# A change to a kernel

A Trainium2 kernel in raw Bass. Each change is traced through the code before it is run; then its result is given, and at the end why.

## The inputs

From the reference program:

~~~python
D_MODEL = 1024
BATCH = 1
SEQ = 512
DEPTH = 1
DEC_BATCH = 8
DEC_SEQ = 1
PAST_LEN = 512
PAGE_SIZE = 128
SSD_HEADS = 16
SSD_HEAD_DIM = 64
SSD_WIDTH = SSD_HEADS * SSD_HEAD_DIM
SSD_GROUPS = 2
SSD_STATE = 128
SSD_CONV = 4
SSD_CONV_DIM = SSD_WIDTH + 2 * SSD_GROUPS * SSD_STATE
SSD_CHUNK = 128
SC_WIDTH = 512
SC_CONV = 3
SB_HEADS = 8
SB_HEAD_DIM = 64
SB_WIDTH = SB_HEADS * SB_HEAD_DIM
SB_BLOCK = 128
SB_BIAS_INIT = -6.0
N_BRANCHES = 3
D_FF = 2816
EPS = 1e-6
IN_SPLITS = (N_BRANCHES * D_MODEL, SSD_WIDTH, SSD_CONV_DIM, SSD_HEADS,
             SC_WIDTH, SC_WIDTH, SC_WIDTH, SB_WIDTH, SB_WIDTH, SB_WIDTH)
IN_COLS = sum(IN_SPLITS)
kernel_name = "hybrid_ssd_shortconv_stickbreaking_macaron_step"
~~~

The reference program's inputs, by name, type and shape:

~~~text
x_prompt: float32 [1, 512, 1024]
x_sample: float32 [8, 1, 1024]
cache_sb_k: float32 [1, 40, 128, 8, 64]
cache_sb_v: float32 [1, 40, 128, 8, 64]
page_table: int32 [8, 4]
state_ssd: float32 [1, 8, 16, 64, 128]
state_ssd_conv: float32 [1, 8, 3, 1536]
state_sc_conv: float32 [1, 8, 2, 512]
ffn1_norm: float32 [1, 1024]
ffn1_w_gate: float32 [1, 1024, 2816]
ffn1_w_up: float32 [1, 1024, 2816]
ffn1_w_down: float32 [1, 2816, 1024]
mix_norm: float32 [1, 1024]
w_in: float32 [1, 1024, 8720]
gate_bias: float32 [1, 3072]
ssd_conv_w: float32 [1, 4, 1536]
ssd_conv_b: float32 [1, 1536]
ssd_dt_bias: float32 [1, 16]
ssd_a_log: float32 [1, 16]
ssd_d: float32 [1, 16]
ssd_norm: float32 [1, 1024]
sc_conv_w: float32 [1, 3, 512]
sb_q_norm: float32 [1, 64]
sb_k_norm: float32 [1, 64]
sb_logit_bias: float32 [1, 8]
w_proj_a: float32 [1, 1024, 1024]
w_proj_b: float32 [1, 512, 1024]
w_proj_c: float32 [1, 512, 1024]
w_out: float32 [1, 1024, 1024]
ffn2_norm: float32 [1, 1024]
ffn2_w_gate: float32 [1, 1024, 2816]
ffn2_w_up: float32 [1, 1024, 2816]
ffn2_w_down: float32 [1, 2816, 1024]
~~~

## The kernel

This version passes the check below. Parts that the changes do not touch are left out, as marked.

~~~python
from contextlib import ExitStack
import concourse.bass as bass
from concourse import mybir
F32 = mybir.dt.float32
F32R = mybir.dt.float32r
I32 = mybir.dt.int32
ALU = mybir.AluOpType
ACT = mybir.ActivationFunctionType
AX_X = mybir.AxisListType.X
ds = bass.ds
P = 128
D = 1024
NP = 512
NS = 8
T = NP + NS
HALF = T // 2
DT = D // P
D_FF = 2816
FT = D_FF // P
EPS = 1e-6
HD = 64
SB_HEADS = 8
SB_T = SB_HEADS * HD // P
PAGES = 4
SSD_HEADS = 16
SSD_T = SSD_HEADS * HD // P
GROUPS = 2
GT = SSD_T // GROUPS
CH = NP // P
XBC_T = SSD_T + 2 * GROUPS
SC_T = 4
# ... lines 32 to 36 left out
COL_SCC = COL_SCB + SC_T * P
COL_SCX = COL_SCC + SC_T * P
COL_Q = COL_SCX + SC_T * P
COL_K = COL_Q + SB_T * P
COL_V = COL_K + SB_T * P
KMAX = 8
STAGES = 4
# ... lines 44 to 50 stand in the diff
GATE_SLOTS = 4
SLOTS = 4
# ... lines 53 to 56 left out
U_GATE, O_GATE = U_ATT + 8 * SB_T, O_ATT + 8 * SB_T
U_SSD, O_SSD = U_GATE + GATES - G_POST, O_GATE + GATES - G_POST
U_POST, O_POST = U_SSD + 3 * SC_T, O_SSD + 3 * SC_T
U_MERGE, O_MERGE = U_POST + G_POST, O_POST + G_POST
# ... lines 61 to 65 left out
SCORE_AT = [0, 512, 1024, 896]
SCORE_W = [512, 384, 256, 128]
# ... lines 68 to 71 left out
        self.sem, self.n = sem, n
    def now(self, i, k=0):
        return self.n * i + (self.n + k + 1)
    def before(self, i, k=0):
# ... lines 76 to 78 left out
        self.eng, self.sem, self.n, self.step = eng, sem, 0, 0
# ... lines 80 to 88 left out
def build(nc, ins, outs):
    ctx = ExitStack()
    with ctx:
        def sb(name, shape, dt=F32):
            return ctx.enter_context(nc.sbuf_tensor(name, shape, dt))
        def sem(name):
            return ctx.enter_context(nc.semaphore(name))
# ... lines 96 to 101 left out
        w_hi = sb("w_hi", [P, SPLITS, KMAX, P], F32R)
        w_lo = sb("w_lo", [P, SPLITS, KMAX, P], F32R)
        rstd = sb("rstd", [P, T])
        sumsq = sb("sumsq", [P, T])
        sq = sb("sq", [P, T])
        silu = sb("silu", [P, T])
        prod = sb("prod", [P, T])
        ones = sb("ones", [P, P])
        ident = sb("ident", [P, P])
        upto = sb("upto", [P, P])
        after = sb("after", [P, P])
# ... lines 113 to 115 left out
        conv_w = sb("conv_w", [P, 5, XBC_T])
# ... lines 117 to 121 left out
        eps = sb("eps", [P, 1])
        one = sb("one", [P, 1])
        table = sb("table", [1, NS * PAGES], I32)
        ps = ctx.enter_context(nc.psum_tensor("ps", [P, 8, 512], F32))
        flat = ps[:, :, :].rearrange("p b c -> p (b c)")
        def plan(at, *tenants):
            made = []
            for name, shape, dt in tenants:
                size = 4
                for n in shape[1:]:
                    size *= n
                made.append(nc.alloc_sbuf_tensor_at(name, shape, dt, offset=arena_at + at))
                at += (size + 31) // 32 * 32
            assert at <= ARENA, (tenants[0][0], at, ARENA)
            return made + [at]
        x, after_x = plan(0, ("x", [P, DT, T], F32))
        hid_hi, hid_lo, _ = plan(after_x, ("hid_hi", [P, FT, T], F32R), ("hid_lo", [P, FT, T], F32R))
# ... lines 139 to 151 stand in the diff
            ("lg", [P, 2, SCORES], F32), ("spl", [P, 2, SCORES], F32), ("strict", [P, P], F32))
        pages, q_row, qb, zd, lgd, spd, end_sample = plan(
            end_branch, ("pages", [P, SLOTS, PAGES, 512], F32), ("q_row", [SB_T * NS, P], F32),
            ("qb", [P, SB_T, NS, P], F32), ("zd", [P, PAGES, NS, SB_HEADS], F32),
            ("lgd", [P, PAGES, NS, SB_HEADS], F32), ("spd", [P, PAGES, NS, SB_HEADS], F32))
        expand, _ = plan(end_sample - 4 * 3 * 256 - 4 * NS * 512, ("expand", [SSD_HEADS, SSD_T, P], F32))
        (bt, ct, dt_tok, la_tok, cs_tok, to_end, ch_dec, cs_t, sprev, scprev, cdec, ctmp, dtda, dtda_t, xdd, bc_row,
# ... lines 159 to 181 left out
        def acc(o):
            return ps[:, 2 * (o % 2):2 * (o % 2) + 2, 0:HALF]
        def halves(ap):
            return ap.rearrange("p (a b) -> p a b", a=2)
# ... lines 186 to 188 left out
        unit_split = sem("unit_split")
        hi_ready = sem("hi_ready")
        unit_done = sem("unit_done")
        acc_read = sem("acc_read")
# ... lines 193 to 205 left out
        out_written = sem("out_written")
# ... lines 207 to 218 left out
        v_turned = signal("v_turned", 1)
        v_tok_ready = signal("v_tok_ready", 1)
# ... lines 221 to 241 left out
        taild_ready = sem("taild_ready")
        wd_raw = sem("wd_raw")
# ... lines 244 to 249 stand in the diff
        cb_ready = sem("cb_ready")
        yc_sampled = sem("yc_sampled")
# ... lines 252 to 255 left out
        prep_d = sem("prep_d")
# ... lines 257 to 259 left out
        zs_ready = sem("zs_ready")
# ... lines 261 to 277 left out
        y_ready = signal("y_ready", 2)
# ... lines 279 to 282 left out
        sample_done = signal("sample_done", 2)
        ysq_ready = sem("ysq_ready")
        ysum_ready = sem("ysum_ready")
        ysum_spread = sem("ysum_spread")
        yroot_ready = sem("yroot_ready")
        yhi_ready = sem("yhi_ready")
        yprod_ready = sem("yprod_ready")
        y_split = sem("y_split")
        gate_landed = [sem(f"gate_landed{b}") for b in range(GATE_SLOTS)]
        gate_open = sem("gate_open")
        b_done = sem("b_done")
# ... lines 294 to 305 left out
        def round_unit(u0, step, kt):
            s, r = u0 % STAGES, u0 % SPLITS
            nc.scalar.wait_ge(w_landed[s], 16 * (u0 // STAGES + 1) + 16 // STAGES * step)
            nc.scalar.wait_ge(unit_done, u0 + 1 + step)
            nc.scalar.activation(w_hi[:, r, 0:kt, :], stage[:, s, 0:kt, :], ACT.Copy).then_inc(hi_ready, 1)
        def rest_unit(u0, step, kt):
            s, r = u0 % STAGES, u0 % SPLITS
            nc.vector.wait_ge(hi_ready, u0 + 1 + step)
            nc.vector.tensor_tensor(w_lo[:, r, 0:kt, :], stage[:, s, 0:kt, :], w_hi[:, r, 0:kt, :].bitcast(F32),
                                    ALU.subtract).then_inc(unit_split, 1)
# ... lines 316 to 462 left out
        def _(act):
# ... lines 464 to 539 left out
            def pass_gate(g, step=0, first=(U_GATE, O_GATE)):
                round_unit(first[0] + g + 1, step, DT)
                keep_gate(first[1] + g, g, step)
# ... lines 543 to 556 left out
            act.wait_ge(prep_d, 2)
            nc.scalar.activation(row_l, row_s, ACT.Ln).then_inc(prep_a, 1)
            act.wait_ge(wd_raw, 1)
            nc.scalar.activation(zd[:, :, :, :], zd[:, :, :, :], ACT.Exp).then_inc(wd_ready, 1)
            pass_gate(G0_PREP + 1)
            act.wait_ge(prep_d, 3)
            nc.scalar.activation(dtda_t[:, 1, :], la_t[:, NP:T], ACT.Exp).then_inc(prep_a, 1)
            pass_gate(G0_PREP + 2)
            act.wait_ge(prep_d, 5)
            nc.scalar.activation(to_end[:, :, :], to_end[:, :, :], ACT.Exp).then_inc(prep_a, 1)
            nc.scalar.activation(ch_dec[:, :, :], flat[:, 7 * 512:7 * 512 + CH * SSD_HEADS].rearrange(
                "p (c h) -> p c h", c=CH), ACT.Exp).then_inc(prep_a, 1)
# ... lines 569 to 583 stand in the diff
                act.wait_ge(cs_spread.sem, cs_spread.now(0, h - 2))
                nc.scalar.activation(head_cs[e], cs_t[:, 0:NP], ACT.Copy, scale=ident[0:SSD_HEADS, h:h + 1]
                                     ).then_inc(head_cs_ready.sem, 1)
            def decays(t, e):
                act.wait_ge(seg_ready.sem, seg_ready.now(0, 2 * t + e))
                nc.scalar.activation(csc[:, e, :], ps[:, (6, 4)[e], :], ACT.Exp).then_inc(ecs_ready.sem, 1)
                nc.scalar.activation(gbuf[:, e, :], gbuf[:, e, :], ACT.Exp).then_inc(decay_ready.sem, 1)
            silus(0)
            act.wait_ge(prep_d, 7)
            for e in range(2):
                pick(0, e)
# ... lines 595 to 619 stand in the diff
                slot = n % GATE_SLOTS
                act.wait_ge(gate_landed[slot], 16 * (n // GATE_SLOTS + 1))
                nc.scalar.activation(gates[:, slot, :], gates[:, slot, :], ACT.Sigmoid, bias=gate_b[:, column:column + 1]
                                     ).then_inc(gate_open, 1)
            for c in range(DT):
# ... lines 625 to 644 stand in the diff
                open_gate(2 * DT + c)
                act.wait_ge(merged, c + 1)
                nc.scalar.activation(m_hi[:, c, :], (prod, silu)[c % 2][:, :], ACT.Copy).then_inc(m_hi_ready, 1)
            for c in range(DT):
                round_unit(U_OUT + c + 1, 0, DT)
# ... lines 650 to 654 left out
        def _(dve):
            link = Chain(dve, dve_step)
            dve.sem_inc(unit_split, STAGES)
# ... lines 658 to 726 left out
            with dve.Fori(0, SB_T) as t:
# ... lines 728 to 760 left out
                take(0, halves(qr[:, :]))
                dve.wait_ge(kv_written, 32 * t + 32)
                take(1, halves(kr[:, :]))
                take(2, halves(vr[:, :]))
                for k, (raw, hat, inv) in enumerate(((qr, qh, sq), (kr, kh, prod))):
                    dve.wait_ge(qk_root.sem, qk_root.now(t, k))
                    nc.vector.scalar_tensor_tensor(hat[:, :], raw[:, :], qk_g[:, k:k + 1], inv[:, :], ALU.mult,
# ... lines 768 to 776 stand in the diff
                softplus(0)
# ... lines 778 to 783 stand in the diff
                scaled(xb[:, ds(3 * t, 1), 3:3 + T].rearrange("p o (a b) -> p (o a) b", a=2), O_ATT + 5
                       ).then_inc(acc_read, 1)
                bias_z(1)
                mask_weights(0)
                rest_unit(U_ATT + 7, up, DT)
                softplus(1)
                wait_unit(dve, U_ATT + 6, up)
                scaled(xb[:, ds(3 * t + 1, 1), 3:3 + T].rearrange("p o (a b) -> p (o a) b", a=2), O_ATT + 6
                       ).then_inc(acc_read, 1)
# ... lines 793 to 796 left out
                scaled(xb[:, ds(3 * t + 2, 1), 3:3 + T].rearrange("p o (a b) -> p (o a) b", a=2), O_ATT + 7
                       ).then_inc(acc_read, 1)
                dve.wait_ge(pv_done.sem, pv_done.now(t, 1))
                nc.vector.tensor_copy(yc[:, ds(t, 1), 0:NP], ps[:, 7:8, :]).then_inc(yc_ready.sem, 1)
            link.end(SB_T)
            dve.wait_ge(q_turned, 1)
            nc.vector.tensor_copy(q_row[:, :], ps[0:SB_T * NS, 4, 0:P]).then_inc(q_row_ready, 1)
            dve.wait_ge(qk_normed.sem, qk_normed.now(SB_T - 1, 1))
# ... lines 805 to 812 stand in the diff
                    dve.wait_ge(kq_ready.sem, kq_ready.now(i, b))
                    nc.vector.tensor_reduce(zd[:, :, ds(SLOTS * i + b, 1), :].rearrange("p g o h -> p (g o) h"),
                                            pages[:, b, :, :].rearrange("p g (h d) -> p g h d", d=HD), AX_X, ALU.add
# ... lines 816 to 821 left out
            R = SSD_HEADS
            nc.vector.tensor_scalar(dt_t[:, :], dt_t[:, :], ssd_rows[:, 0:1], None, ALU.add).then_inc(prep_d, 1)
# ... lines 824 to 844 left out
            nc.vector.tensor_scalar(la_t[:, :], dt_t[:, :], ssd_rows[:, 1:2], -1.0, ALU.mult, ALU.mult
                                    ).then_inc(prep_d, 1)
# ... lines 847 to 850 left out
            nc.vector.tensor_copy(la_tok[:, :, :], ps[:, 5, 0:CH * R].rearrange(tok, c=CH)).then_inc(prep_d, 1)
# ... lines 852 to 854 left out
            nc.vector.tensor_tensor(to_end[:, :, :], ps[:, 7, 0:CH * R].rearrange(tok, c=CH), cs_tok[:, :, :],
                                    ALU.subtract).then_inc(prep_d, 1)
            pass_gate(G0_PREP + 3)
            dve.wait_ge(prep_p, 3)
# ... lines 859 to 877 stand in the diff
            link(nc.vector.tensor_tensor(cdec[:, :, :], sprev[:, :, 0, :], tap(0), ALU.mult))
            for src, k in ((sprev[:, :, 1, :], 1), (sprev[:, :, 2, :], 2), (xb[:, :, 3 + NP:3 + T], 3)):
# ... lines 880 to 886 stand in the diff
            tile_conv(0)
            dve.wait_ge(prep_a, 11)
            link(nc.vector.tensor_tensor(xdd[:, :, :], cdec[:, 0:SSD_T, :], dtda[:, :, 0, :], ALU.mult))
            dve.wait_ge(bc_turned, 1)
            nc.vector.tensor_copy(bc_row[:, :], ps[0:2 * GROUPS * NS, 4, 0:P]).then_inc(bc_row_ready, 1)
            with dve.Fori(0, NS // SLOTS) as i:
# ... lines 893 to 898 left out
            for e in range(2):
                rows = slice(HD * e, HD * e + HD)
                nc.vector.tensor_copy(yc[rows, :, NP:T], pvd[rows, e]).then_inc(yc_sampled, 1)
# ... lines 902 to 905 left out
            for g in range(GROUPS):
                dve.wait_ge(cb_made, g + 1)
                chunks = "p (c l) -> p c l"
                nc.vector.tensor_tensor(cb[:, g, :].rearrange(chunks, c=CH), ps[:, 6 + g, :].rearrange(chunks, c=CH),
                                        upto[:, :].unsqueeze(1).broadcast_to([P, CH, P]), ALU.mult
# ... lines 911 to 916 stand in the diff
                                        ps[:, 4, :].rearrange("p (c h d) -> p c h d", c=CH, h=2),
                                        dt_tok[:, :, 2 * t:2 * t + 2].unsqueeze(3).broadcast_to([P, CH, 2, HD]),
                                        ALU.mult).then_inc(xd_ready.sem, 1)
            def tile_states(t):
# ... lines 921 to 923 left out
                last = nc.vector.tensor_copy(hin[:, 1, :], ps[:, 5, 0:P])
                for c in range(1, CH):
                    link(last)
                    for e in range(2):
                        cols = slice(HD * e, HD * e + HD)
                        last = nc.vector.scalar_tensor_tensor(
# ... lines 930 to 932 left out
            def head_seg(t, e):
                h = 2 * t + e
                dve.wait_ge(cs_spread.sem, cs_spread.now(0, h))
                for c in range(CH):
                    last = nc.vector.tensor_scalar(gbuf[:, e, P * c:P * c + P], ps[:, (6, 4)[e], P * c:P * c + P],
# ... lines 938 to 943 left out
            def tile_y(t):
                x_t = xs[t % 2]
                dve.wait_ge(y_summed.sem, y_summed.now(0, t))
                link(nc.vector.scalar_tensor_tensor(x_t, x_t, ssd_cols[:, 0, t:t + 1], ps[:, 7, :], ALU.mult, ALU.add))
                nc.vector.tensor_tensor(zs[:, t, 0:NP], zs[:, t, 0:NP], x_t, ALU.mult).then_inc(y_ready.sem, 1)
            def sample_outer(t):
                if t % GT == 0:
                    dve.wait_ge(bc_landed, 32 * (t // GT + 1))
                nc.vector.tensor_tensor(stmp[:, :, :], bb[:, :, :],
                                        xdd[:, t, :].unsqueeze(2).broadcast_to([P, NS, P]), ALU.mult
                                        ).then_inc(outer_ready.sem, 1)
            def sample_y(t):
                dve.wait_ge(state_ready.sem, state_ready.now(0, t))
                link(nc.vector.tensor_tensor(stmp[:, :, :], state[:, t % 2, :, :], cbb[:, :, :], ALU.mult))
                link(nc.vector.tensor_reduce(ydec[:, :], stmp[:, :, :], AX_X, ALU.add))
                link(nc.vector.scalar_tensor_tensor(ydec[:, :], cdec[:, t, :], ssd_cols[:, 0, t:t + 1], ydec[:, :],
                                                    ALU.mult, ALU.add))
                nc.vector.tensor_tensor(zs[:, t, NP:T], zs[:, t, NP:T], ydec[:, :], ALU.mult
                                        ).then_inc(sample_done.sem, 1)
            def sc_unit(it, j):
                u, o = U_SSD + 3 * it + j, O_SSD + 3 * it + j
                wait_unit(dve, u)
                if j == 0:
                    scaled(halves(silu[:, :]), o).then_inc(acc_read, 1)
                    wait_output(dve, o)
                    link(nc.vector.tensor_tensor(silu[:, :], silu[:, :], rstd[:, :], ALU.mult))
                elif j == 1:
                    nc.vector.tensor_tensor(halves(scx[:, 2:2 + T]), acc(o), halves(silu[:, :]), ALU.mult
                                            ).then_inc(acc_read, 1)
                    wait_output(dve, o)
                    nc.vector.tensor_copy(sctail[:, it, :], scx[:, NP:2 + T]).then_inc(sc_tail_copied, 1)
                    link(nc.vector.tensor_scalar(prod[:, 0:NP], scx[:, 0:NP], sc_w[:, 0, it:it + 1], None, ALU.mult))
                    for n in range(1, 3):
                        link(nc.vector.scalar_tensor_tensor(prod[:, 0:NP], scx[:, n:n + NP], sc_w[:, n, it:it + 1],
                                                            prod[:, 0:NP], ALU.mult, ALU.add))
                    link(nc.vector.tensor_scalar(prod[:, NP:T], scx[:, 2 + NP:2 + T], sc_w[:, 2, it:it + 1], None,
                                                 ALU.mult))
                    for n in range(2):
                        link(nc.vector.scalar_tensor_tensor(prod[:, NP:T], scprev[:, it, n, :],
                                                            sc_w[:, n, it:it + 1], prod[:, NP:T], ALU.mult, ALU.add))
                    link(nc.vector.tensor_tensor(prod[:, :], prod[:, :], rstd[:, :], ALU.mult))
                else:
                    nc.vector.tensor_tensor(halves(yb[:, it, :]), acc(o), halves(prod[:, :]), ALU.mult
                                            ).then_inc(acc_read, 1)
            for t in range(SSD_T):
                it = t // 2
                u = U_SSD + 3 * it
# ... lines 991 to 1009 stand in the diff
                                        y_hi[:, first:first + tiles, :].bitcast(F32), ALU.subtract).then_inc(y_split, 1)
            post = (U_POST - (GATES - G_POST), O_POST - (GATES - G_POST))
            pass_gate(GATES - 2, first=post)
# ... lines 1013 to 1018 left out
            for c in range(DT):
                rest_unit(U_MERGE + c + 1, 0, DT)
                for n, (done, dst) in enumerate(((b_done, part[:, c, :]), (unit_done, silu[:, :]))):
                    dve.wait_ge(gate_open, 2 * c + n + 1)
                    dve.wait_ge(done, c + 1 if n == 0 else SPLITS + U_MERGE + c + 1)
                    nc.vector.tensor_tensor(halves(dst), acc(O_MERGE + n), halves(gates[:, (2 * c + n) % GATE_SLOTS, :]),
# ... lines 1025 to 1040 stand in the diff
                rest_unit(U_MERGE_A + c + 1, 0, DT)
                dve.wait_ge(gate_open, 2 * DT + c + 1)
# ... lines 1043 to 1045 left out
                nc.vector.tensor_tensor(halves(total[:, :]), acc(O_MERGE_A + c),
                                        halves(gates[:, (2 * DT + c) % GATE_SLOTS, :]), ALU.mult).then_inc(acc_read, 1)
# ... lines 1048 to 1062 left out
        def _(pool):
# ... lines 1064 to 1096 left out
            nc.gpsimd.affine_select(out=e2, in_=e2, compare_op=ALU.is_ge, fill=0.0, base=HD - 1,
                                    pattern=[[-1, SSD_T * P]], channel_multiplier=HD).then_inc(expand_set, 1)
            def state_ap(dram, t):
                return dram[0, :, 2 * t:2 * t + 2].rearrange("b e p n -> (e p) b n")
            def load_state(t):
                k = t % 2
                if t >= 2:
                    pool.wait_ge(state_written[k], 16 * (t // 2))
                    pool.wait_ge(sample_done.sem, sample_done.now(0, t - 2))
                pool.dma_start(state[:, k, :, :], state_ap(ins["state_ssd"], t)).then_inc(state_landed[k], 16)
            def load_bc(g):
                for k, dst in enumerate((bb, cbb)):
                    rows = bc_kept[(GROUPS * k + g) * NS:(GROUPS * k + g + 1) * NS, :]
                    pool.dma_start(dst[:, :, :].rearrange("p b n -> p (b n)"),
# ... lines 1111 to 1122 stand in the diff
                    load_bc(1)
                pool.wait_ge(xd_ready.sem, xd_ready.now(0, t))
                pool.wait_ge(states_ready.sem, states_ready.now(0, t - 1))
                nc.gpsimd.tensor_tensor(xde[:, :, :].rearrange("p c (h d) -> p c h d", h=2),
                                        xd[:, :, :].rearrange("p c (h d) -> p c h d", h=2),
                                        to_end[:, :, 2 * t:2 * t + 2].unsqueeze(3).broadcast_to([P, CH, 2, HD]),
                                        ALU.mult).then_inc(xde_ready.sem, 1)
                for e in range(2):
                    pool.wait_ge(ecs_ready.sem, ecs_ready.now(0, 2 * t + e))
                    nc.gpsimd.tensor_tensor(csc[:, e, :], csc[:, e, :], ct[:, t // GT, :], ALU.mult
                                            ).then_inc(csc_ready.sem, 1)
                pool.wait_ge(hin_ready.sem, hin_ready.now(0, t))
                pool.dma_start(outs["ssd_p"][:, P * t:P * t + P], hin[:, CH, :]).then_inc(hfin_written[0], 16)
                if t < SSD_T - 1:
                    load_state(t + 1)
                k = t % 2
                pool.wait_ge(state_landed[k], 16 * (t // 2 + 1))
                link(nc.gpsimd.tensor_tensor(state[:, k, :, :], state[:, k, :, :],
                                             dtda[:, t, 1, :].unsqueeze(2).broadcast_to([P, NS, P]), ALU.mult))
                pool.wait_ge(outer_ready.sem, outer_ready.now(0, t))
                nc.gpsimd.tensor_tensor(state[:, k, :, :], state[:, k, :, :], stmp[:, :, :], ALU.add
# ... lines 1144 to 1149 stand in the diff
            def load_back(n):
                c = n // 2 if n < 2 * DT else n - 2 * DT
                g = (1 + n % 2) * DT + c if n < 2 * DT else c
                slot = n % GATE_SLOTS
                if n >= GATE_SLOTS:
                    wait_output(pool, O_MERGE + n - GATE_SLOTS)
                pool.dma_start(gates[:, slot, :], gates_kept[:, g, :]).then_inc(gate_landed[slot], 16)
            pool.wait_ge(y_split, 2)
# ... lines 1158 to 1175 stand in the diff
        @block.tensor
        def _(pe):
            def stats(n):
                pe.wait_ge(sumsq_ready, DT * (n + 1))
                for h in range(2):
                    mm = nc.tensor.matmul(ps[:, 4 + h, 0:HALF], ones[:, :], sumsq[:, h * HALF:(h + 1) * HALF],
                                          start=True, stop=True)
                mm.then_inc(stats_ready, 1)
# ... lines 1184 to 1200 left out
            with pe.Fori(0, SB_T) as t:
                def unit(j):
                    multiply_unit(U_ATT + j, 8 * t, O_ATT + j, 8 * t, DT, xg)
# ... lines 1204 to 1213 left out
                def scores(e):
                    pe.wait_ge(qk_normed.sem, qk_normed.now(t, 1))
                    if e:
                        pe.wait_ge(tail_taken.sem, tail_taken.now(t, 0))
                    rows = slice(HD * e, HD * e + HD)
                    for j in range(CH):
                        mm = nc.tensor.matmul(flat[:, 2048 + SCORE_AT[j]:2048 + SCORE_AT[j] + SCORE_W[j]],
                                              kh[rows, P * j:P * j + P], qh[rows, P * j:NP], start=True, stop=True)
                    mm.then_inc(scored.sem, 1)
                def tails(e):
                    pe.wait_ge(sp_ready.sem, sp_ready.now(t, e))
                    for j in range(CH):
                        at = SCORE_AT[j]
                        mm = nc.tensor.matmul(flat[:, 2048 + at:2048 + at + SCORE_W[j]], after[:, :],
                                              spl[:, e, at:at + SCORE_W[j]], start=True, stop=j == CH - 1)
                        for later in range(j + 1, CH):
                            skip = P * (later - j)
                            mm = nc.tensor.matmul(flat[:, 2048 + at + skip:2048 + at + SCORE_W[j]], ones[:, :],
                                                  spl[:, e, SCORE_AT[later]:SCORE_AT[later] + SCORE_W[later]],
                                                  start=False, stop=later == CH - 1)
                    mm.then_inc(tail_summed.sem, 1)
                def values(e):
                    pe.wait_ge(w_ready.sem, w_ready.now(t, e))
                    pe.wait_ge(v_tok_ready.sem, v_tok_ready.now(t))
                    cols = slice(HD * e, HD * e + HD)
                    for j in range(CH):
                        mm = nc.tensor.matmul(ps[cols, 7, P * j:NP], v_tok[:, j, cols],
                                              zb[:, e, SCORE_AT[j]:SCORE_AT[j] + SCORE_W[j]],
                                              start=j == 0, stop=j == CH - 1)
                    mm.then_inc(pv_done.sem, 1)
                unit(0)
                unit(1)
# ... lines 1246 to 1264 stand in the diff
            def gate(g, step=0, first=(U_GATE, O_GATE)):
                multiply_unit(first[0] + g, step, first[1] + g, step, DT, xg)
            nc.tensor.transpose(ps[0:SB_T * NS, 4, 0:P], qdec[:, :, :].rearrange("p t b -> p (t b)"), ident[:, :]
                                ).then_inc(q_turned, 1)
            for g in range(G_PRE):
                gate(g)
# ... lines 1271 to 1276 left out
            for g in range(PAGES):
                for later in range(g, PAGES):
                    mm = nc.tensor.matmul(ps[:, 6, W8 * g:W8 * g + W8], (after if later == g else ones)[:, :],
# ... lines 1280 to 1282 left out
            R = SSD_HEADS
            gate(G0_PREP + 1)
            pe.wait_ge(prep_d, 3)
            for c in range(CH):
                for bank, src in ((4, dt_t), (5, la_t)):
                    mm = nc.tensor.transpose(ps[:, bank, R * c:R * c + R], src[:, P * c:P * c + P], ident[0:R, 0:R])
# ... lines 1289 to 1294 left out
            nc.tensor.matmul(ps[:, 7, 0:CH * R], ones[:, :], lt, start=True, stop=True).then_inc(prep_p, 1)
            gate(G0_PREP + 3)
            pe.wait_ge(prep_d, 5)
# ... lines 1298 to 1301 left out
            for t in range(SSD_T):
                mm = nc.tensor.matmul(ps[:, 5, 2 * NS * t:2 * NS * t + 2 * NS], expand[:, t, :],
                                      dtda_t[:, :, :].rearrange("p k b -> p (k b)"), start=True, stop=True)
            mm.then_inc(prep_p, 1)
            pe.wait_ge(prep_d, 7)
# ... lines 1307 to 1313 stand in the diff
                for b in range(SLOTS):
                    gate(G0_V + b, SLOTS * i)
                    pe.wait_ge(page_landed[b], 64 * i + 64 * (NS // SLOTS + 1))
                    for t in range(SB_T):
                        for g in range(PAGES):
                            mm = nc.tensor.matmul(ps[:, 7, ds(i * (2 * SB_T * SLOTS) + 2 * (SB_T * b + t), 2)],
# ... lines 1320 to 1322 left out
                    mm.then_inc(pvd_done.sem, 1)
            for g in range(GROUPS):
                for c in range(CH):
                    mm = nc.tensor.transpose(ps[:, 4 + g, P * c:P * c + P], bt[:, g, P * c:P * c + P], ident[:, :])
                mm.then_inc(b_turned, 1)
            pe.wait_ge(yc_sampled, 2)
            for g in range(GROUPS):
                for c in range(CH):
                    cols = slice(P * c, P * c + P)
                    mm = nc.tensor.matmul(ps[:, 6 + g, cols], bt[:, g, cols], ct[:, g, cols], start=True, stop=True)
# ... lines 1333 to 1335 left out
            for t in range(SSD_T):
# ... lines 1337 to 1352 left out
                for c in range(CH):
                    mm = nc.tensor.matmul(ps[:, 5, P * c:P * c + P], b_tok[:, t // GT, c, :], xde[:, c, :], start=True,
# ... lines 1355 to 1358 left out
                for e in range(2):
                    pe.wait_ge(g_ready.sem, g_ready.now(0, 2 * t + e))
                    pe.wait_ge(csc_ready.sem, csc_ready.now(0, 2 * t + e))
                    if e == 0:
                        pe.wait_ge(hin_ready.sem, hin_ready.now(0, t))
                        pe.wait_ge(y_ready.sem, y_ready.now(0, t - 1))
                    rows = slice(HD * e, HD * e + HD)
                    for c in range(CH):
                        cols = slice(P * c, P * c + P)
                        nc.tensor.matmul(ps[rows, 7, cols], xd[:, c, rows], gbuf[:, e, cols], start=True, stop=False)
                        mm = nc.tensor.matmul(ps[rows, 7, cols], hin[:, c, rows], csc[:, e, cols], start=False,
                                              stop=True)
# ... lines 1371 to 1400 stand in the diff
                    multiply_unit(U_MERGE_A + c, 2 * i, O_MERGE_A + c, 2 * i, DT,
                                  lambda k: (y_hi[:, k, :], y_lo[:, k, :]))
            pe.wait_ge(m_ready, DT)
            with pe.Fori(0, 2) as i:
# ... lines 1405 to 1458 left out
~~~

## The check

Each version is built for the chip and then run in the instruction-level simulator with its race detector on. The run must end, and the outputs must be finite and agree with the reference within bounds. A version can fail by a data race, a semaphore race, a deadlock, NaN or inf, wrong values, a read of memory that it has not written, or a refusal by the build. The simulator fills memory that was never written with NaN and refuses most reads of bytes that still belong to an earlier tile.

## Change 1, to the kernel above

~~~diff
--- before.py
+++ after.py
@@ -44,7 +44,7 @@
 SPLITS = 2
 DOWN_K = [(0, 8), (8, 7), (15, 7)]
 GATES = 3 * DT
-G_PRE, G_K, G_V, G_POST = 1, NS, NS, 2
+G_PRE, G_K, G_V, G_POST = 2, NS, NS, 2
 G_PREP = GATES - G_PRE - G_K - G_V - G_POST
 G0_PREP = G_PRE + G_K
 G0_V = G0_PREP + G_PREP
@@ -139,13 +139,13 @@
         m_hi, m_lo, y_hi, y_lo, _ = plan(ARENA - 4 * T * 48, ("m_hi", [P, DT, T], F32R), ("m_lo", [P, DT, T], F32R),
                                          ("y_hi", [P, 16, T], F32R), ("y_lo", [P, 16, T], F32R))
         part, _ = plan(ARENA - 4 * T * 40, ("part", [P, DT, T], F32))
-        gates, ysum_b, ysq_b, end_gates = plan(after_x, ("gates", [P, GATE_SLOTS, T], F32), ("ysum_b", [P, T], F32),
-                                         ("ysq_b", [P, T], F32))
+        gates, end_gates = plan(after_x, ("gates", [P, GATE_SLOTS, T], F32))
         assert end_gates <= ARENA - 4 * T * 48
         zs, yc, yb, xb, qdec, dt_t, la_t, end_branch = plan(
             0, ("zs", [P, SSD_T, T], F32), ("yc", [P, SB_T, T], F32), ("yb", [P, SC_T, T], F32),
             ("xb", [P, XBC_T, 3 + T], F32), ("qdec", [P, SB_T, NS], F32), ("dt_t", [SSD_HEADS, T], F32),
             ("la_t", [SSD_HEADS, T], F32))
+        ysq, ysum, _ = plan(4 * T * (SSD_T + SB_T + SC_T), ("ysq", [P, 2, T], F32), ("ysum", [P, GROUPS, T], F32))
         qr, kr, vr, qh, kh, v_tok, zb, lg, spl, strict, _ = plan(
             end_branch, ("qr", [P, T], F32), ("kr", [P, T], F32), ("vr", [P, T], F32), ("qh", [P, T], F32),
             ("kh", [P, T], F32), ("v_tok", [P, CH, P], F32), ("zb", [P, 2, SCORES], F32),
@@ -244,6 +244,7 @@
         wd_ready = sem("wd_ready")
         pvd_done = signal("pvd_done", SLOTS)
         expand_set = sem("expand_set")
+        bc_conved = sem("bc_conved")
         b_turned = sem("b_turned")
         b_tok_ready = sem("b_tok_ready")
         cb_made = sem("cb_made")
@@ -569,15 +570,14 @@
             pass_gate(G0_PREP + 3)
             for k in range(4):
                 part = (bt, ct)[k // 2][:, k % 2, :]
-                act.wait_ge(prep_d, 8 + k)
+                act.wait_ge(bc_conved, k + 1)
                 nc.scalar.activation(part, part, ACT.Silu).then_inc(prep_a, 1)
-            act.wait_ge(prep_d, 12)
+            act.wait_ge(prep_d, 8)
             nc.scalar.activation(cdec[:, :, :], cdec[:, :, :], ACT.Silu).then_inc(prep_a, 1)
-            pass_gate(G0_PREP + 4)
-            assert G_PREP == 5
+            nc.scalar.activation(zs[:, :, :], zs[:, :, :], ACT.Silu).then_inc(zs_ready, 1)
+            assert G_PREP == 4
             def silus(t):
                 act.wait_ge(conv_ready.sem, conv_ready.now(0, t))
-                nc.scalar.activation(zs[:, t, :], zs[:, t, :], ACT.Silu).then_inc(zs_ready, 1)
                 nc.scalar.activation(xs[t % 2], xs[t % 2], ACT.Silu).then_inc(xs_ready.sem, 1)
             def pick(t, e):
                 h = 2 * t + e
@@ -595,25 +595,42 @@
             with act.Fori(0, NS // SLOTS) as i:
                 for b in range(SLOTS):
                     pass_gate(G0_V + b, SLOTS * i)
+            def square_y(t):
+                act.wait_ge(y_ready.sem, y_ready.now(0, t))
+                act.wait_ge(sample_done.sem, sample_done.now(0, t))
+                if t >= 2:
+                    act.wait_ge(ysum_ready, t - 1)
+                nc.scalar.activation(ysq[:, t % 2, :], zs[:, t, :], ACT.Square).then_inc(ysq_ready, 1)
             for t in range(SSD_T):
                 u = U_SSD + 3 * (t // 2)
-                round_unit(u + (1, 2)[t % 2], 0, DT)
                 decays(t, 0)
                 decays(t, 1)
+                if t % 2:
+                    round_unit(u + 2, 0, DT)
                 if t < SSD_T - 1:
                     pick(t + 1, 0)
                     pick(t + 1, 1)
                     silus(t + 1)
-                if t % 2:
-                    round_unit(u + 3, 0, DT)
+                round_unit(u + (1, 3)[t % 2], 0, DT)
+                if t == GT:
+                    act.wait_ge(out_written, 64)
+                if t >= GT:
+                    for n in range(2 * (t - GT), min(2 * (t - GT) + 2, SSD_T - 1)):
+                        square_y(n)
             def split_y(first, src, n, tiles):
                 act.wait_ge(yprod_ready, n + 1)
                 nc.scalar.activation(y_hi[:, first:first + tiles, :], src, ACT.Copy).then_inc(yhi_ready, 1)
             post = (U_POST - (GATES - G_POST), O_POST - (GATES - G_POST))
             pass_gate(GATES - 2, first=post)
+            square_y(SSD_T - 1)
             split_y(8, yb[:, :, :], 0, 4)
             split_y(12, yc[:, :, :], 1, 4)
             pass_gate(GATES - 1, first=post)
+            for g in range(GROUPS):
+                act.wait_ge(ysum_spread, g + 1)
+                link(nc.scalar.activation(halves(ysum[:, g, :]), ps[:, 4 + 2 * g:6 + 2 * g, 0:HALF], ACT.Ln,
+                                          bias=eps[:, 0:1], scale=1.0 / (GT * P)))
+                nc.scalar.activation(ysum[:, g, :], ysum[:, g, :], ACT.Exp, scale=-0.5).then_inc(yroot_ready, 1)
             def open_gate(n):
                 c = n // 2 if n < 2 * DT else n - 2 * DT
                 column = (1 + n % 2) * DT + c if n < 2 * DT else c
@@ -625,20 +642,8 @@
                 round_unit(U_MERGE + c + 1, 0, DT)
                 open_gate(2 * c)
                 open_gate(2 * c + 1)
-                if c < GT:
-                    for g, t in ((0, c), (1, GT + c)):
-                        if c:
-                            act.wait_ge(ysum_ready, 2 * c - 1 + g)
-                        nc.scalar.activation((sq, ysq_b)[g][:, :], zs[:, t, :], ACT.Square).then_inc(ysq_ready, 1)
-                if c == GT:
-                    for g in range(GROUPS):
-                        dst = (sumsq, ysum_b)[g][:, :]
-                        act.wait_ge(ysum_spread, g + 1)
-                        link(nc.scalar.activation(halves(dst), ps[:, 4 + 2 * g:6 + 2 * g, 0:HALF], ACT.Ln,
-                                                  bias=eps[:, 0:1], scale=1.0 / (GT * P)))
-                        nc.scalar.activation(dst, dst, ACT.Exp, scale=-0.5).then_inc(yroot_ready, 1)
-                if c >= DT - GROUPS:
-                    g = c - (DT - GROUPS)
+                if c in (2, 4):
+                    g = c // 2 - 1
                     split_y(GT * g, zs[:, GT * g:GT * g + GT, :], 2 + g, GT)
             for c in range(DT):
                 round_unit(U_MERGE_A + c + 1, 0, DT)
@@ -768,9 +773,6 @@
                                                    ALU.mult).then_inc(qk_normed.sem, 1)
                 dve.wait_ge(qk_normed.sem, qk_normed.now(t, 0))
                 link(nc.vector.tensor_copy(qdec[:, ds(t, 1), :], qh[:, NP:T].unsqueeze(1)))
-                dve.wait_ge(v_turned.sem, v_turned.now(t))
-                nc.vector.tensor_copy(v_tok[:, :, :], ps[:, 7, :].rearrange("p (c d) -> p c d", c=CH)
-                                      ).then_inc(v_tok_ready.sem, 1)
                 take_z(0)
                 bias_z(0)
                 rest_unit(U_ATT + 5, up, DT)
@@ -778,6 +780,9 @@
                 wait_unit(dve, U_ATT + 4, up)
                 scaled(zs[:, ds(2 * t + 1, 1), :].rearrange("p o (a b) -> p (o a) b", a=2), O_ATT + 4
                        ).then_inc(acc_read, 1)
+                dve.wait_ge(v_turned.sem, v_turned.now(t))
+                nc.vector.tensor_copy(v_tok[:, :, :], ps[:, 7, :].rearrange("p (c d) -> p c d", c=CH)
+                                      ).then_inc(v_tok_ready.sem, 1)
                 take_tail(0)
                 rest_unit(U_ATT + 6, up, DT)
                 wait_unit(dve, U_ATT + 5, up)
@@ -805,8 +810,19 @@
             def pass_gate(g, step=0, first=(U_GATE, O_GATE)):
                 rest_unit(first[0] + g + 1, step, DT)
                 take_gate(first[0] + g, first[1] + g, g, step)
+            def conv(dst, t):
+                link(nc.vector.tensor_scalar(dst, xb[:, t, 0:NP], conv_w[:, 0, t:t + 1], conv_w[:, 4, t:t + 1],
+                                             ALU.mult, ALU.add))
+                for k in range(1, 4):
+                    last = nc.vector.scalar_tensor_tensor(dst, xb[:, t, k:k + NP], conv_w[:, k, t:t + 1], dst,
+                                                          ALU.mult, ALU.add)
+                    if k < 3:
+                        link(last)
+                return last
             for g in range(G_PRE):
                 pass_gate(g)
+                for k in range(GROUPS):
+                    conv((bt, ct)[g][:, k, :], SSD_T + GROUPS * g + k).then_inc(bc_conved, 1)
             with dve.Fori(0, NS // SLOTS) as i:
                 for b in range(SLOTS):
                     pass_gate(G_PRE + b, SLOTS * i)
@@ -859,19 +875,6 @@
             nc.vector.tensor_copy(cs_t[:, 0:NP], ps[0:R, 4, :]).then_inc(prep_d, 1)
             nc.vector.tensor_copy(dtda[:, :, :, :], ps[:, 5, 0:SSD_T * 2 * NS].rearrange(
                 "p (t k b) -> p t k b", t=SSD_T, k=2)).then_inc(prep_d, 1)
-            def conv(dst, t):
-                link(nc.vector.tensor_scalar(dst, xb[:, t, 0:NP], conv_w[:, 0, t:t + 1], conv_w[:, 4, t:t + 1],
-                                             ALU.mult, ALU.add))
-                for k in range(1, 4):
-                    last = nc.vector.scalar_tensor_tensor(dst, xb[:, t, k:k + NP], conv_w[:, k, t:t + 1], dst,
-                                                          ALU.mult, ALU.add)
-                    if k < 3:
-                        link(last)
-                return last
-            for k in range(2):
-                conv(bt[:, k, :], SSD_T + k).then_inc(prep_d, 1)
-            for k in range(2):
-                conv(ct[:, k, :], SSD_T + GROUPS + k).then_inc(prep_d, 1)
             dve.wait_ge(conv_in, 32)
             def tap(k):
                 return conv_w[:, k, :].unsqueeze(2).broadcast_to([P, XBC_T, NS])
@@ -880,7 +883,6 @@
                 link(nc.vector.tensor_tensor(ctmp[:, :, :], src, tap(k), ALU.mult))
                 link(nc.vector.tensor_tensor(cdec[:, :, :], cdec[:, :, :], ctmp[:, :, :], ALU.add))
             nc.vector.tensor_tensor(cdec[:, :, :], cdec[:, :, :], tap(4), ALU.add).then_inc(prep_d, 1)
-            pass_gate(G0_PREP + 4)
             def tile_conv(t):
                 dve.wait_ge(y_ready.sem, y_ready.now(0, t - 2))
                 conv(xs[t % 2], t).then_inc(conv_ready.sem, 1)
@@ -911,6 +913,7 @@
                                         ).then_inc(cb_ready, 1)
             dve.wait_ge(cb_ready, GROUPS)
             gates_stored(dve, GATES - G_POST)
+            dve.wait_ge(zs_ready, 1)
             def tile_xd(t):
                 dve.wait_ge(xs_turned.sem, xs_turned.now(0, t))
                 nc.vector.tensor_tensor(xd[:, :, :].rearrange("p c (h d) -> p c h d", h=2),
@@ -991,19 +994,25 @@
                 tile_xd(t)
                 head_seg(t, 0)
                 head_seg(t, 1)
-                rest_unit(u + (1, 2)[t % 2], 0, DT)
+                if t:
+                    tile_y(t - 1)
+                if t and t % 2 == 0:
+                    sc_unit(it - 1, 2)
                 tile_states(t)
                 head_g(t, 0)
                 head_g(t, 1)
-                sample_outer(t)
-                sc_unit(it, (0, 1)[t % 2])
+                if t % 2:
+                    rest_unit(u + 2, 0, DT)
                 if t < SSD_T - 1:
                     tile_conv(t + 1)
-                if t % 2:
-                    rest_unit(u + 3, 0, DT)
-                    sc_unit(it, 2)
-                tile_y(t)
-                sample_y(t)
+                if t:
+                    sample_y(t - 1)
+                sample_outer(t)
+                sc_unit(it, t % 2)
+                rest_unit(u + (1, 3)[t % 2], 0, DT)
+            sc_unit(SC_T - 1, 2)
+            tile_y(SSD_T - 1)
+            sample_y(SSD_T - 1)
             def low_y(first, src, n, tiles):
                 dve.wait_ge(yhi_ready, n + 1)
                 nc.vector.tensor_tensor(y_lo[:, first:first + tiles, :], src,
@@ -1025,16 +1034,15 @@
                                             ALU.mult).then_inc(acc_read, 1)
                 wait_output(dve, O_MERGE + 2 * c + 1)
                 link(nc.vector.tensor_tensor(part[:, c, :], part[:, c, :], silu[:, :], ALU.add))
-                if c >= DT - GROUPS - 1 and c < DT - 1:
-                    g = c - (DT - GROUPS - 1)
+                if c in (1, 3):
+                    g = c // 2
                     dve.wait_ge(yroot_ready, g + 1)
-                    inv = (sumsq, ysum_b)[g]
                     for t in range(GT * g, GT * g + GT):
                         last = nc.vector.scalar_tensor_tensor(zs[:, t, :], zs[:, t, :], ssd_cols[:, 1, t:t + 1],
-                                                              inv[:, :], ALU.mult, ALU.mult)
+                                                              ysum[:, g, :], ALU.mult, ALU.mult)
                     last.then_inc(yprod_ready, 1)
-                if c >= DT - GROUPS:
-                    g = c - (DT - GROUPS)
+                if c in (2, 4):
+                    g = c // 2 - 1
                     low_y(GT * g, zs[:, GT * g:GT * g + GT, :], 2 + g, GT)
             for c in range(DT):
                 total = (prod, silu)[c % 2]
@@ -1111,12 +1119,20 @@
                                    rows.rearrange("b n -> (b n)").partition_broadcast(P)).then_inc(bc_landed, 16)
             pool.wait_ge(bc_row_ready, 1)
             pool.dma_start(bc_kept, bc_row[:, :]).then_inc(bc_row_kept, 16)
+            def add_y(t):
+                total = ysum[:, t // GT, :]
+                pool.wait_ge(ysq_ready, t + 1)
+                if t % GT == 0:
+                    nc.gpsimd.tensor_copy(total, ysq[:, t % 2, :]).then_inc(ysum_ready, 1)
+                else:
+                    pool.wait_ge(ysum_ready, t)
+                    nc.gpsimd.tensor_tensor(total, total, ysq[:, t % 2, :], ALU.add).then_inc(ysum_ready, 1)
             pool.wait_ge(pvd_done.sem, pvd_done.now(NS // SLOTS - 1, SLOTS - 1))
             pool.wait_ge(bc_row_kept, 16)
             load_bc(0)
             load_state(0)
             pool.wait_ge(prep_a, 11)
-            pool.wait_ge(prep_d, 12)
+            pool.wait_ge(prep_d, 8)
             for t in range(SSD_T):
                 if t == GT:
                     pool.wait_ge(sample_done.sem, sample_done.now(0, t - 1))
@@ -1144,6 +1160,9 @@
                                         ).then_inc(state_ready.sem, 1)
                 pool.wait_ge(state_ready.sem, state_ready.now(0, t))
                 pool.dma_start(state_ap(outs["ssd_s"], t), state[:, k, :, :]).then_inc(state_written[k], 16)
+                if t >= GT:
+                    for n in range(2 * (t - GT), 2 * (t - GT) + 2):
+                        add_y(n)
             pool.wait_ge(hfin_written[0], 16 * SSD_T)
             for k in range(2):
                 pool.wait_ge(state_written[k], 16 * SC_T)
@@ -1158,18 +1177,7 @@
             gates_stored(pool, GATES)
             for n in range(GATE_SLOTS):
                 load_back(n)
-            for c in range(GT):
-                for g in range(GROUPS):
-                    total, src = (sumsq, ysum_b)[g][:, :], (sq, ysq_b)[g][:, :]
-                    pool.wait_ge(ysq_ready, 2 * c + g + 1)
-                    if c == 0:
-                        nc.gpsimd.tensor_copy(total, src).then_inc(ysum_ready, 1)
-                    else:
-                        pool.wait_ge(ysum_ready, 2 * c - 1 + g)
-                        nc.gpsimd.tensor_tensor(total, total, src, ALU.add).then_inc(ysum_ready, 1)
-                for n in range(2):
-                    load_back(GATE_SLOTS + 2 * c + n)
-            for n in range(GATE_SLOTS + 2 * GT, GATES):
+            for n in range(GATE_SLOTS, GATES):
                 load_back(n)
             pool.wait_ge(y_split, 4)
             add_squares(2)
@@ -1246,19 +1254,19 @@
                 head_sums(0, sq)
                 unit(2)
                 head_sums(1, prod)
+                unit(3)
+                scores(0)
+                unit(4)
                 wait_output(pe, O_ATT + 2, 8 * t)
                 pe.wait_ge(qk_root.sem, qk_root.now(t, 1))
                 for c in range(CH):
                     mm = nc.tensor.transpose(ps[:, 7, P * c:P * c + P], vr[:, P * c:P * c + P], ident[:, :])
                 mm.then_inc(v_turned.sem, 1)
-                unit(3)
-                scores(0)
-                unit(4)
                 tails(0)
                 unit(5)
                 scores(1)
+                unit(6)
                 values(0)
-                unit(6)
                 tails(1)
                 unit(7)
                 values(1)
@@ -1307,7 +1315,6 @@
             pe.wait_ge(prep_a, 11)
             nc.tensor.transpose(ps[0:2 * GROUPS * NS, 4, 0:P], cdec[:, SSD_T:XBC_T, :].rearrange("p t b -> p (t b)"),
                                 ident[:, :]).then_inc(bc_turned, 1)
-            gate(G0_PREP + 4)
             pe.wait_ge(wd_ready, 1)
             pe.wait_ge(prep_a, 6)
             with pe.Fori(0, NS // SLOTS) as i:
@@ -1371,30 +1378,27 @@
                 mm.then_inc(y_summed.sem, 1)
             for g in range(GATES - G_POST, GATES):
                 gate(g, first=(U_POST - (GATES - G_POST), O_POST - (GATES - G_POST)))
-            pe.wait_ge(y_split, 2)
-            for part in range(2):
-                with pe.Fori(0, 2) as i:
-                    for c in range(2):
-                        u, o = U_MERGE + 4 * part + c, O_MERGE + 8 * part + 2 * c
-                        r = u % SPLITS
-                        pe.wait_ge(unit_split, STAGES + u + 1 + 2 * i)
-                        for n in range(2):
-                            pe.wait_ge(acc_read, o + n + 1 + 4 * i)
-                            for k in range(4):
-                                for m, (wt, v) in enumerate(((w_hi, y_hi), (w_hi, y_lo), (w_lo, y_hi))):
-                                    for h in range(2):
-                                        mm = nc.tensor.matmul(acc(o + n)[:, h, :], wt[:, r, 4 * n + k, :],
-                                                              v[:, 8 + 4 * n + k, h * HALF:(h + 1) * HALF],
-                                                              start=k == 0 and m == 0, stop=k == 3 and m == 2)
-                            mm.then_inc((b_done, unit_done)[n], 1)
-                if part == 0:
-                    pe.wait_ge(ysum_ready, SSD_T)
-                    for g in range(GROUPS):
-                        for h in range(2):
-                            mm = nc.tensor.matmul(ps[:, 4 + 2 * g + h, 0:HALF], ones[:, :],
-                                                  (sumsq, ysum_b)[g][:, h * HALF:(h + 1) * HALF], start=True,
-                                                  stop=True)
-                        mm.then_inc(ysum_spread, 1)
+            pe.wait_ge(ysum_ready, SSD_T)
+            for g in range(GROUPS):
+                for h in range(2):
+                    mm = nc.tensor.matmul(ps[:, 4 + 2 * g + h, 0:HALF], ones[:, :],
+                                          ysum[:, g, h * HALF:(h + 1) * HALF], start=True, stop=True)
+                mm.then_inc(ysum_spread, 1)
+            with pe.Fori(0, DT // 2) as i:
+                for c in range(2):
+                    u, o = U_MERGE + c, O_MERGE + 2 * c
+                    r = u % SPLITS
+                    pe.wait_ge(unit_split, STAGES + u + 1 + 2 * i)
+                    for n in range(2):
+                        pe.wait_ge(y_split, n + 1)
+                        pe.wait_ge(acc_read, o + n + 1 + 4 * i)
+                        for k in range(4):
+                            for m, (wt, v) in enumerate(((w_hi, y_hi), (w_hi, y_lo), (w_lo, y_hi))):
+                                for h in range(2):
+                                    mm = nc.tensor.matmul(acc(o + n)[:, h, :], wt[:, r, 4 * n + k, :],
+                                                          v[:, 8 + 4 * n + k, h * HALF:(h + 1) * HALF],
+                                                          start=k == 0 and m == 0, stop=k == 3 and m == 2)
+                        mm.then_inc((b_done, unit_done)[n], 1)
             pe.wait_ge(y_split, 4)
             with pe.Fori(0, DT // 2) as i:
                 for c in range(2):
~~~

### Trace

1. The diff, hunk by hunk.
 - `G_PRE` 1→2, so `G_PREP` 5→4 and `G0_PREP` 9→10; `G0_V` stays 14.
 - `gates` loses `ysum_b`, `ysq_b`; new `ysq`, `ysum` at arena offset 4*T*16.
 - New semaphore `bc_conved`.
 - ACT prep: waits `bc_conved` k+1 and `prep_d` 8; one Silu over all of `zs`; one gate fewer.
 - ACT tile loop: `square_y`, reordered `round_unit`; group roots move before the merge.
 - ACT merge: squares and roots removed, `split_y` at c = 2, 4.
 - DVE attention: the `v_tok` copy from bank 7 moves later.
 - DVE: `conv` of `bt`, `ct` moves into the `G_PRE` loop; the old convs and a gate go; `zs_ready` wait added.
 - DVE tile loop: `tile_y` and `sample_y` run one tile late; `sc_unit`, `rest_unit` reordered.
 - DVE merge: `ysum` as inverse root, at c = 1, 3.
 - Pool: `add_y` in the tile loop, `prep_d` 8, simpler `load_back`.
 - PE: V transpose later, `values(0)` after `unit(6)`, one gate fewer, spread matmuls before one merge loop.

2. Gate counts. 24-2-8-8-2 = 4 = `G_PREP`, which agrees with `assert G_PREP == 4`. Prep gates 10 to 13 remain, and V starts at 14 as before. The removal of gate `G0_PREP + 4` is made on ACT, DVE and PE alike. This closes.

3. Where do `ysq` and `ysum` lie? A tile is 520*4 = 2080 bytes, so they start at 16*2080 = 33280, the start of `xb`, and end at 33280 + 8320 = 41600. An `xb` row is 523*4 = 2092 bytes, so tiles 0 to 3 are covered (4*2092 = 8368). The first write is `square_y(0)` at t = 4, after `act.wait_ge(out_written, 64)`. ACT ran `silus(4)` in iteration 3, which waits `conv_ready` for tile 4, so the convs of tiles 0 to 3 have finished, and the sample taps came before them. What `out_written` counts is left out. `part` begins at `ARENA - 83200`; the old assertion over `end_gates` = 29120 implies `ARENA` ≥ 128960, so `part` begins at 45760 or later. No overlap follows there.

4. Are the early convs ordered after the writes of `xb`? Tiles 8 and 9 are read after gate 0, tiles 10 and 11 after gate 1. Accumulators alternate over two bank pairs. Gate 0 is output 32 counted from `O_ATT` and reuses the pair of output 30; gate 1 reuses that of output 31. Outputs 29, 30 and 31 wrote `xb` tiles 9, 10 and 11 and incremented `acc_read`. If `multiply_unit` waits for the pair to be read, as the accumulator pattern requires, gate 0's result covers tiles up to 10 and gate 1's covers 11. The body of `multiply_unit` and the placement of `bt` and `ct` are left out, so neither gives a finding.

5. `prep_d` count. The four conv increments leave the sequence, and the last one, `tap(4)`, moves from 12 to 8. The ACT and Pool waits both become 8. The ACT increments of `prep_a` keep their order, so 11 still marks the `cdec` Silu. `zs_ready` reaches 1 from the single Silu, which suits `dve.wait_ge(zs_ready, 1)`. These close.

6. Attention. `v_tok` is now copied after `scaled(... O_ATT + 4)`, and PE transposes V into bank 7 after `unit(4)`. DVE waits `v_turned`; PE `values(0)` waits `v_tok_ready`, incremented before `take_tail(0)`. `tails(0)` needs `sp_ready` from `softplus(0)`, which precedes the copy in DVE order. No cycle appears.

7. Tile loop, first trip, t = 0. DVE: `tile_xd(0)`, segments, `tile_states(0)`, `head_g`, `tile_conv(1)`, `sample_outer(0)`. `tile_y(0)` and `sample_y(0)` move to trip 1. Pool trip 0: `xde`, `csc`, the `hin` store, `load_state(1)`, the state update and `add`. `load_state(1)` has t < 2 and waits for nothing from samples.

8. Trip 1. Pool calls `load_state(2)` after `hin_ready` of tile 1, and it waits `sample_done.now(0, 0)`. DVE `sample_y(0)` in trip 1 comes after `tile_states(1)`, which produces that `hin`. The Pool wait is met. Trips 2 and 3 behave alike: the samples needed are those of t-1, produced in the same DVE trip after the states.

9. Trip 4, t = GT. Each group has SSD_T // GROUPS = 4 tiles. Pool's first lines there are unchanged:
 `if t == GT: pool.wait_ge(sample_done.sem, sample_done.now(0, t - 1))`, then `load_bc(1)`, and only then the wait on `xd_ready` and the product into `xde`.
 `sample_done` is `signal("sample_done", 2)`, and `now(0, 3)` is 2*0 + (2 + 3 + 1) = 6. Is that four real samples? The same formula makes the first real increment `now(0, 0)` = 3, so a start credit of 2 is implied; 6 needs `sample_y` of tiles 0 to 3.
 At the end of DVE trip 3, only `sample_y(0)`, `sample_y(1)`, `sample_y(2)` have run, and the count is 5.

10. When does `sample_y(3)` run? In DVE trip 4, after
 `tile_xd(4)`, `head_seg(4, 0)`, `head_seg(4, 1)`, `tile_y(3)`, `sc_unit(1, 2)`, `tile_states(4)`, `head_g(4, ...)`, `tile_conv(5)`, then `sample_y(t - 1)`.
 `tile_states(4)` copies `ps[:, 5, 0:P]` into `hin[:, 1, :]`. Bank 5 is filled on PE by `nc.tensor.matmul(ps[:, 5, ...], b_tok[...], xde[:, c, :], ...)`. Pool writes `xde` and signals `xde_ready`, which PE must have before reading `xde`.

11. Could `tile_states(4)` proceed without Pool's trip 4? Its wait stands in lines left out, as does PE's wait on `xde_ready`. The data flow is printed in full, though: the states of tile 4 need the `xde` of tile 4, and Pool produces that after the `sample_done` wait. In the earlier version `sample_y(3)` closed DVE trip 3, so the wait was met in time. Now the chain is DVE `tile_states(4)` → PE states of tile 4 → Pool `xde` of tile 4 → `sample_done` 6 → DVE `sample_y(3)`, which lies behind `tile_states(4)` on the same in-order queue. The Trainium skill's page on PSUM states that VectorE and GpSimdE queues are strict FIFO, so neither engine can step past. DVE stops for ever. ACT and PE then also stop, since their next tiles need DVE.

12. Could another increment lift the count to 6? The printed increments are the one in `sample_y`; `sample_done` is otherwise only waited on, and a larger start credit would break the waits that guard reuse of `state`. Nothing printed lifts it.

13. The rest, briefly. `square_y` at t = 4 asks for tiles 0 and 1, already produced; at t = 5 tile 2 waits `ysum_ready` 1 from Pool's trip 4, and t = 7 takes only tile 6, leaving 7 to the later call. Pool's `add_y` covers 0 to 7 in order. The spread matmuls wait `ysum_ready` 8 and the roots feed c = 1 and c = 3. These would fit if trip 4 were passed. `ysum` operands are SBUF on Pool, legal since GpSimd touches no PSUM there.

14. Weighing. The cycle at tile 4 is reached on every schedule, because each link is an in-order queue or a data dependence. The hidden placement of `bt` and `ct` and the hidden meaning of `out_written` are only possible faults. The forecast is a hang in the fifth tile of the SSD loop, with Pool waiting for `sample_done` 6 while DVE waits for states that Pool has to feed.

Verdict before the run: it deadlocks (chance of passing: 3 in 100).

### Result

The version deadlocked.

~~~text
DeadlockException: Deadlock detected!
simulate(): machine quiescent with 6 timeline(s) still parked — deadlock:
  Core 0: DVE waits for PE, PE waits for PL, PL waits for DVE.
  The program has branches, so an instruction said to be still to come may never run.
  Core 0: DVE is stuck at I-3468 (EventSemaphore, just before kernel.py:927): states_ready (Sem185) is 6 and must be >= 7. PE I-7724 (Matmult, kernel.py:1361) would add 1, but comes 4 instructions after I-7720, where PE is stuck; 3 more instructions would add to it.
  Core 0: PE is stuck at I-7720 (EventSemaphore, just before kernel.py:1361): xde_ready (Sem184) is 6 and must be >= 7. PL I-4322 (TensorTensor, kernel.py:1142) would add 1, but comes 3 instructions after I-4318, where PL is stuck; 3 more instructions would add to it.
  Core 0: PL is stuck at I-4318 (DMACopy, kernel.py:1118): sample_done (Sem204) is 5 and must be >= 6. DVE I-3498 (TensorTensor, kernel.py:964) would add 1, but comes 17 instructions after I-3468, where DVE is stuck; 4 more instructions would add to it.
  Core 0: ACT is stuck at I-2118 (Activation, kernel.py:581): conv_ready (Sem180) is 7 and must be >= 8. DVE I-3490 (TensorScalarPtr, kernel.py:817) would add 1, but comes 13 instructions after I-3468, where DVE is stuck; 2 more instructions would add to it.
  Core 0: SP is stuck at I-1215 (DMACopy, kernel.py:306): unit_split (Sem106) is 134 and must be >= 135. DVE I-3507 (TensorTensor, kernel.py:315) would add 1, but comes 22 instructions after I-3468, where DVE is stuck; 58 more instructions would add to it.
~~~

## Trying a fix

Steps 9 to 11 found it: `sample_done` is 5 and PL needs 6, PE's `xde_ready` is 6 of 7, DVE's `states_ready` is 6 of 7. Only `load_bc(1)` needs that wait; `xde` does not, so both can follow the `csc` and `hin` work.

~~~diff
--- before.py
+++ after.py
@@ -1135,7 +1135,4 @@
             pool.wait_ge(prep_d, 8)
             for t in range(SSD_T):
-                if t == GT:
-                    pool.wait_ge(sample_done.sem, sample_done.now(0, t - 1))
-                    load_bc(1)
                 pool.wait_ge(xd_ready.sem, xd_ready.now(0, t))
                 pool.wait_ge(states_ready.sem, states_ready.now(0, t - 1))
@@ -1150,4 +1147,7 @@
                 pool.wait_ge(hin_ready.sem, hin_ready.now(0, t))
                 pool.dma_start(outs["ssd_p"][:, P * t:P * t + P], hin[:, CH, :]).then_inc(hfin_written[0], 16)
+                if t == GT:
+                    pool.wait_ge(sample_done.sem, sample_done.now(0, t - 1))
+                    load_bc(1)
                 if t < SSD_T - 1:
                     load_state(t + 1)
~~~

Pool now makes `xde` of tile 4 first, so `tile_states(4)` and then `sample_y(3)` can run. `bb` and `cbb` are still replaced only after `sample_done` 6, and before `sample_outer(4)` needs them. `load_state(5)` already waits for the same count at that place. The remaining risk is what the hang hid: the reuse of `xb` by `ysq` and `ysum`, what `out_written` 64 counts, and the last trips. Their printed waits appear to close. Chance of passing: 83 in 100.

The patched version passed the check.

The run confirms that tile 4 now gets through and that the later trips, which the hang hid, hold in the simulator; the patched version was not run on a chip. The patch cures the fault and keeps the late `sample_y`. It gives up starting `load_bc(1)` ahead of the `xde` and `csc` work. Running `sample_y(3)` before `tile_states(4)` on DVE would be another place to mend; it was not tried.

## Why change 1 failed

The rule is that a wait on one in-order queue must be met by work that does not itself stand behind anything that queue has still to feed. It comes from the strict FIFO queues and the at-least count. Before the change, `sample_y(t)` closed each DVE trip, so the count was 6 before tile 4's states were needed.

A chip would hang too (not run): the Trainium skill's page on debugging hangs lists unsatisfiable semaphore waits as a usual cause.

The trace in hindsight. The forecast was right, by the right cause, and steps 9 to 11 decided it. The message confirms the two links that step 11 inferred from left-out waits, the one on `states_ready` and the one on `xde_ready`.

One slip, in step 11: "ACT and PE then also stop, since their next tiles need DVE". For PE this is false: it is a member of the ring, stuck in tile 4 itself on Pool's `xde_ready`. ACT fits: it is stuck on `conv_ready` for tile 5.

Steps 3 and 4 left `out_written`, `multiply_unit` and the placement of `bt` and `ct` open. The patched version keeps those lines, so its pass settles them for the simulator only.

To carry over. When a change moves a producer later on one in-order queue, as to the next loop trip here, recount every wait on its semaphore on the other queues, special trips such as `t == GT` included, and check that nothing the delayed producer now stands behind depends on work queued after such a wait.
